# A change to a kernel

A Trainium2 kernel in Tile. Each change is traced through the code before it is run; then its result is given, and at the end why.

## The inputs

From the reference program:

~~~python
D_MODEL = 1024
BATCH = 1
SEQ = 2048
DEPTH = 2
N_A_LAYERS = DEPTH // 2
N_B_LAYERS = DEPTH - N_A_LAYERS
EPS = 1e-6
CHUNK = 128
A_WIDTH = 2 * D_MODEL
A_GROUP_WIDTH = 256
A_GROUPS = A_WIDTH // A_GROUP_WIDTH
HEAD_DIM = 128
DILATED_GROUPS = ((128, 1), (512, 4), (2048, 16))
N_GROUPS = len(DILATED_GROUPS)
Q_HEADS_PER_GROUP = D_MODEL // HEAD_DIM
KV_HEADS_PER_GROUP = 2
Q_PER_KV = Q_HEADS_PER_GROUP // KV_HEADS_PER_GROUP
N_Q_HEADS = N_GROUPS * Q_HEADS_PER_GROUP
N_KV_HEADS = N_GROUPS * KV_HEADS_PER_GROUP
B_WIDTH = Q_HEADS_PER_GROUP * HEAD_DIM
BAND = 128
kernel_name = "yoco_gmlp_dilated_hybrid"
_drawn_inputs = setup_inputs
def setup_inputs(seed: int = 0) -> dict:
    key = jax.random.key(seed)
    ks = jax.random.split(key, 24)
    nrm = lambda k, shape, sc: jax.random.normal(k, shape, jnp.float32) * sc
    D = D_MODEL
    return {
        "x": nrm(ks[0], (BATCH, SEQ, D), 1.0),
        "c": nrm(ks[1], (BATCH, D), 1.0),
        "a_ada_w": nrm(ks[2], (N_A_LAYERS, D, 3 * D), 0.5 * D ** -0.5),
        "a_ada_b": nrm(ks[3], (N_A_LAYERS, 3 * D), 0.01),
        "a_norm_g": 1.0 + nrm(ks[4], (N_A_LAYERS, D), 0.05),
        "a_w_in": nrm(ks[5], (N_A_LAYERS, D, 3 * A_WIDTH), D ** -0.5),
        "a_sgu_g": 1.0 + nrm(ks[6], (N_A_LAYERS, A_WIDTH), 0.05),
        "a_w_spatial": nrm(ks[7], (N_A_LAYERS, A_GROUPS, CHUNK, CHUNK), 0.5 * CHUNK ** -0.5),
        "a_b_spatial": 1.0 + nrm(ks[8], (N_A_LAYERS, A_GROUPS, CHUNK), 0.01),
        "a_w_out": nrm(ks[9], (N_A_LAYERS, A_WIDTH, D), A_WIDTH ** -0.5),
        "kv_ada_w": nrm(ks[10], (D, 2 * D), 0.5 * D ** -0.5),
        "kv_ada_b": nrm(ks[11], (2 * D,), 0.01),
        "kv_norm_g": 1.0 + nrm(ks[12], (D,), 0.05),
        "w_kv": nrm(ks[13], (D, 2 * N_KV_HEADS * HEAD_DIM), D ** -0.5),
        "k_norm_g": 1.0 + nrm(ks[14], (HEAD_DIM,), 0.05),
        "b_ada_w": nrm(ks[15], (N_B_LAYERS, D, 3 * D), 0.5 * D ** -0.5),
        "b_ada_b": nrm(ks[16], (N_B_LAYERS, 3 * D), 0.01),
        "b_norm_g": 1.0 + nrm(ks[17], (N_B_LAYERS, D), 0.05),
        "b_w_in": nrm(ks[18], (N_B_LAYERS, D, N_Q_HEADS * HEAD_DIM + B_WIDTH), D ** -0.5),
        "b_q_norm_g": 1.0 + nrm(ks[19], (N_B_LAYERS, HEAD_DIM), 0.05),
        "b_w_out": nrm(ks[20], (N_B_LAYERS, B_WIDTH, D), B_WIDTH ** -0.5),
    }
def setup_inputs(seed=0):
    import zlib
    import numpy as np
    out = dict(_drawn_inputs(seed))
    spreads = {}
    factors = {'a_ada_b': 8.0,
     'a_norm_g': 5.043,
     'a_sgu_g': 8.0,
     'a_b_spatial': 8.0,
     'kv_ada_b': 8.0,
     'kv_norm_g': 8.0,
     'k_norm_g': 8.0,
     'b_ada_b': 8.0,
     'b_norm_g': 8.0,
     'b_q_norm_g': 8.0}
    for name, (base, spread) in spreads.items():
        noise = np.random.default_rng([zlib.crc32(name.encode()), seed]).standard_normal(out[name].shape)
        drawn = base * np.exp(spread * noise) if base else spread * noise
        out[name] = __import__('jax').numpy.asarray(drawn.astype(out[name].dtype))
    for name, factor in factors.items():
        out[name] = (out[name] * factor).astype(out[name].dtype)
    return out
~~~

## The kernel

This version passes the check below. Parts that the changes do not touch are left out, as marked.

~~~python
from contextlib import ExitStack
import numpy as np
import concourse.bacc as bacc
import concourse.bass as bass
import concourse.tile as tile
from concourse import mybir
from concourse.bass_utils import run_bass_kernel_spmd
from concourse.masks import make_identity
from concourse._compat import with_exitstack
F32 = mybir.dt.float32
F32R = mybir.dt.float32r
AF = mybir.ActivationFunctionType
ALU = mybir.AluOpType
AX = mybir.AxisListType
P = 128
D = 1024
S = 2048
AW = 2048
NQ = 4
TPQ = 4
QT = TPQ * P
NT = S // P
KT = D // P
EPS = 1e-6
NH = 24
DIL = (1, 4, 16)
BIG = 1.0e30
@with_exitstack
def trunk(ctx, tc, out, x, c, a_ada_w, a_ada_b, a_norm_g, a_w_in, a_sgu_g, a_w_spatial,
          a_b_spatial, a_w_out, kv_ada_w, kv_ada_b, kv_norm_g, w_kv, k_norm_g, b_ada_w,
          b_ada_b, b_norm_g, b_w_in, b_q_norm_g, b_w_out, dbg=None):
    nc = tc.nc
    x = x[0]
    out = out[0]
    a_w_in = a_w_in[0]
    a_w_out = a_w_out[0]
    b_w_in = b_w_in[0]
    b_w_out = b_w_out[0]
    cp = ctx.enter_context(tc.tile_pool(name="cp", bufs=1))
    big = ctx.enter_context(tc.tile_pool(name="big", bufs=6))
    wp = ctx.enter_context(tc.tile_pool(name="wp", bufs=8))
    rp = ctx.enter_context(tc.tile_pool(name="rp", bufs=6))
    xp = ctx.enter_context(tc.tile_pool(name="xp", bufs=4))
    ep = ctx.enter_context(tc.tile_pool(name="ep", bufs=6))
    bp = ctx.enter_context(tc.tile_pool(name="bp", bufs=2))
    sp = ctx.enter_context(tc.tile_pool(name="sp", bufs=4))
    tp = ctx.enter_context(tc.tile_pool(name="tp", bufs=8))
    ap_ = ctx.enter_context(tc.tile_pool(name="ap", bufs=2))
    ps = ctx.enter_context(tc.tile_pool(name="ps", bufs=4, space=bass.MemoryType.PSUM))
    dp = ctx.enter_context(tc.tile_pool(name="dp", bufs=1, space=bass.MemoryType.DRAM))
    x1d = dp.tile([S, D], F32, name="x1d")
    kvd = dp.tile([S, 3, 512], F32, name="kvd")
    qd = [dp.tile([S, 2, 520], F32, name=f"qd{g}") for g in range(3)]
    od = [dp.tile([S, D], F32, name=f"od{g}") for g in range(3)]
    std = [dp.tile([S, 16], F32, name=f"std{g}") for g in range(3)]
    zd = dp.tile([S, D], F32, name="zd")
# ... lines 57 to 63 stand in the diff
        for _ in range(n):
            if not fillers:
                return
            g = fillers.pop(0)
            try:
                next(g)
                fillers.append(g)
            except StopIteration:
                pass
    rate = [0, 0]
    def tick(part=1.0):
        rate[1] += rate[0] * part
        n = int(rate[1])
        rate[1] -= n
        fill(n)
    def drain():
        while fillers:
            fill(1)
    def evt(name, dt=F32):
        return ep.tile([P, 512], dt, tag="ev", name=name)
    def pst(name, tag="a"):
        return ps.tile([P, 512], F32, tag=tag, name=name)
    ident = cp.tile([P, P], F32, name="ident")
    make_identity(nc, ident)
    ones = cp.tile([P, 1], F32, name="ones")
    nc.vector.memset(ones, 1.0)
    mhalf = cp.tile([P, 16], F32, name="mhalf")
    nc.vector.memset(mhalf, -0.5)
    def columns(rows, nm):
        vec = evt(f"vec{nm}")
        nc.vector.memset(vec[:, 0:P], 0.0)
        off, o = [], 0
        for r in rows:
            n = r.shape[0] // P
            nc.sync.dma_start(vec[o:o + n, 0:P], r.rearrange("(k p) -> k p", p=P))
            off.append(o)
            o += n
        pv = pst(f"pv{nm}")
        nc.tensor.transpose(pv[:, 0:P], vec[:, 0:P], ident)
        t = cp.tile([P, o], F32, name=f"cols{nm}")
        nc.vector.tensor_copy(t, pv[:, 0:o])
        return [t[:, i:i + r.shape[0] // P] for i, r in zip(off, rows)]
    def load_x(t):
        xt = xp.tile([P, D], F32, tag="xin", name=f"x_{t}")
        nc.sync.dma_start(xt, x[t * P:(t + 1) * P, :])
        return xt
    xts = [load_x(0)]
    c_c, ang_c, aab_c = columns([c[0], a_norm_g[0], a_ada_b[0, 0:2 * D]], "a")
    sc = cp.tile([P, KT], F32, name="sc")
    nc.scalar.activation(sc, c_c, AF.Silu)
    xts += [load_x(t) for t in range(1, TPQ)]
    late = {}
    def late_constants():
        kg, bg, kb, bb, sgu, kn, qn = columns(
            [kv_norm_g, b_norm_g[0], kv_ada_b, b_ada_b[0, 0:2 * D], a_sgu_g[0], k_norm_g,
             b_q_norm_g[0]], "b")
        late.update(kg=kg, bg=bg, kb=kb, bb=bb, sgu=sgu)
        gqk = cp.tile([P, 1], F32, name="gqk")
        nc.vector.tensor_scalar(gqk, kn, qn, float(P) ** -0.5, ALU.mult, ALU.mult)
        b_s = cp.tile([P, 8, P], F32, name="b_s")
        nc.sync.dma_start(b_s, a_b_spatial.rearrange("o g t -> o (g t)").broadcast_to([P, 8 * P])
                          .rearrange("p (g t) -> p g t", g=8))
        late.update(gqk=gqk, b_s=b_s)
    dist = cp.tile([P, 256], F32, name="dist")
    nc.gpsimd.iota(dist, pattern=[[1, 256]], base=-P, channel_multiplier=-1,
                   allow_small_or_imprecise_dtypes=True)
    nc.gpsimd.affine_select(dist, dist, pattern=[[-1, 256]], compare_op=ALU.is_ge,
                            fill=-BIG, base=P, channel_multiplier=1)
    nc.gpsimd.affine_select(dist, dist, pattern=[[1, 256]], compare_op=ALU.is_ge,
                            fill=-BIG, base=0, channel_multiplier=-1)
    slopes = cp.tile([P, NH], F32, name="slopes")
    for h in range(NH):
        nc.gpsimd.memset(slopes[:, h:h + 1], 2.0 ** (-8.0 * (h + 1) / NH) * DIL[h // 8])
    upto = cp.tile([P, P], F32, name="upto")
    nc.gpsimd.memset(upto, 1.0)
    nc.gpsimd.affine_select(upto, upto, pattern=[[1, P]], compare_op=ALU.is_ge, fill=0.0, base=0,
                            channel_multiplier=-1)
    def ada_acc(res, w, c0, nm):
        acc = evt(f"acc_{nm}")
        for k in range(KT):
# ... lines 144 to 159 left out
    def delayed(gen):
        for _ in gen:
            for job in later:
                job[0] -= 1
            while later and later[0][0] <= 0:
                later.pop(0)[1]()
            yield
        while later:
            yield
            later.pop(0)[1]()
    def ada_col(dst, w, c0, bo, nm):
        for h in range(2):
            res = []
            yield from ada_acc(res, w, c0 + h * 512, f"{nm}{h}")
# ... lines 174 to 178 left out
    def ada_affine(dst, w, bo, go, nm):
        yield from ada_col(dst[1], w, 0, bo[:, 0:KT], nm + "sh")
        yield from ada_col(dst[0], w, D, bo[:, KT:2 * KT], nm + "sc")
        later.append([2, lambda: nc.vector.scalar_tensor_tensor(dst[0], dst[0], 1.0, go, ALU.add, ALU.mult)])
    def ada_gate(w, b, i, nm):
        for h in range(2):
            res = []
            cs = slice(h * 512, (h + 1) * 512)
            yield from ada_acc(res, w, 2 * D + h * 512, f"{nm}{h}")
# ... lines 188 to 192 left out
            nc.sync.dma_start(gd[i:i + 1, cs], row)
# ... lines 194 to 202 left out
    def split(hi, lo, src):
        nc.scalar.activation(hi, src, AF.Copy)
        nc.vector.tensor_tensor(lo, src, hi.bitcast(F32), ALU.subtract)
    def wunits(w, k0, n0, nm, nk=KT, ordered=False):
        us = []
        for kk in range(nk):
            u = wp.tile([P, 2, 512], F32R, tag="w", name=f"w_{nm}{kk}")
            raw = rp.tile([P, 512], F32, tag="raw", name=f"raw_{nm}{kk}")
            ld = nc.sync.dma_start(raw, w[(k0 + kk) * P:(k0 + kk + 1) * P, n0:n0 + 512])
            last_ld[0] = ld
            if ordered:
                tc.keep_in_program_order(ld)
            split(u[:, 0, :], u[:, 1, :], raw)
            us.append(u)
        return us
    last_mm, last_ld = [None], [None]
    stores = []
    def store_late(n):
        for s in stores:
            s[0] += 1
        with tc.issue_after(last_ld[0].ins):
            while stores and stores[0][0] >= n:
# ... lines 225 to 228 left out
    def dense(hs, w, n0, nm, evac, early=None, ready=None):
        pts = {}
        for kh, (hh, hl) in enumerate(hs):
            us = wunits(w, kh * KT, n0, f"{nm}_{kh}_") if ready is None else ready
            if len(us) < KT:
                us = us + wunits(w, len(us), n0, f"{nm}_{kh}b_", KT - len(us))
            for pr in range(2):
# ... lines 236 to 238 left out
                for k in range(KT):
                    for t in (2 * pr, 2 * pr + 1):
                        sl = slice(t * P, (t + 1) * P)
                        mm3(pts[t], hh[:, k, sl], hl[:, k, sl], us[k],
# ... lines 243 to 248 left out
                    for t in (2 * pr, 2 * pr + 1):
                        evac(t, pts[t])
    def dense_f(hh, hl, w, n0, nm, evac):
        pts = [pst(f"pd_{nm}_{i}", "d") for i in range(2)]
        for kk in range(0, KT, 4):
            for j in range(0, 4, 2):
                u = wp.tile([P, 2, 2, 256], F32R, tag="w", name=f"w_{nm}{kk + j}")
                raw = rp.tile([P, 2, 256], F32, tag="raw", name=f"raw_{nm}{kk + j}")
                nc.sync.dma_start(
                    raw, w[(kk + j) * P:(kk + j + 2) * P, n0:n0 + 256].rearrange("(k p) n -> p k n", p=P))
                split(u[:, 0], u[:, 1], raw)
                for k in (kk + j, kk + j + 1):
                    for i in range(2):
                        wh = u[:, 0, k % 2, i * P:(i + 1) * P]
                        wl = u[:, 1, k % 2, i * P:(i + 1) * P]
                        nc.tensor.matmul(pts[i], wh, hh[:, k, :], start=k == 0, stop=False)
                        nc.tensor.matmul(pts[i], wh, hl[:, k, :], start=False, stop=False)
                        nc.tensor.matmul(pts[i], wl, hh[:, k, :], start=False, stop=k == KT - 1)
                    tick(0.25)
        for i in range(2):
            evac(i, pts[i])
    def block_of(b):
        return (b_w_in, b * D) if b < 4 else (a_w_in, AW + (b - 4) * D)
    def combine_weights(blocks, where):
        todo = [(b, k) for b in blocks for k in range(4)]
        quads = {}
        def load(i):
            b, k = todo[i]
            w, n0 = block_of(b)
            q = quads[i] = []
            for r in range(2):
                if where == "sums" or where == "both" and i % 2:
                    t = [sum_tile(f"cw{b}{k}{r}{c}")[:, 0:512] for c in range(2)]
                    for c in range(2):
                        nc.sync.dma_start(t[c], w[(4 * r + k) * P:(4 * r + k + 1) * P,
                                                  n0 + c * 512:n0 + (c + 1) * 512])
                else:
                    t = xp.tile([P, 2, 512], F32, tag="xin", name=f"cw{b}{k}{r}")
                    nc.sync.dma_start(t, w[(4 * r + k) * P:(4 * r + k + 1) * P, n0:n0 + D]
                                      .rearrange("p (c n) -> p c n", c=2))
                    t = [t[:, c, :] for c in range(2)]
                q += t
        def combine(i):
            t1, t3, t4, t2 = quads[i]
            e = nc.vector if where == "sums" else nc.gpsimd
            e.tensor_tensor(t1, t3, t1, ALU.subtract)
            e.tensor_tensor(t3, t2, t3, ALU.subtract)
            e.tensor_tensor(t2, t2, t1, ALU.subtract)
            e.tensor_tensor(t4, t4, t2, ALU.subtract)
        def store(i):
            b, k = todo[i]
            t1, t3, t4, t2 = quads.pop(i)
            for j, t in enumerate((t1, t2, t3, t4)):
                nc.sync.dma_start(wt[b][j][k * P:(k + 1) * P, :], t)
            if k == 3:
                combined.add(b)
        for i in range(len(todo) + 2):
            if 0 <= i - 2:
                store(i - 2)
            yield
            if i < len(todo):
                with tc.issue_after(last_ld[0].ins):
                    load(i)
            yield
            if 0 <= i - 1 < len(todo):
                combine(i - 1)
            yield
    combined = set()
    flip = [False]
    jobs, wo = [], {}
    def presplit():
        us, raws = {}, {}
        for i in range(2 * KT + 2):
            if i >= 2:
                nc.sync.dma_start(wod[(i - 2) // KT, (i - 2) % KT], us.pop(i - 2).bitcast(F32))
            if i < 2 * KT:
                n, kk = divmod(i, KT)
                raws[i] = rp.tile([P, 512], F32, tag="raw", name=f"rawo{n}{kk}")
                nc.sync.dma_start(raws[i], b_w_out[kk * P:(kk + 1) * P, n * 512:(n + 1) * 512])
            if 1 <= i <= 2 * KT:
# ... lines 329 to 334 stand in the diff
                q = []
                for r in range(2):
                    t = wp.tile([P, 2, 512], F32, tag="w", name=f"co{h}{k}{r}")
                    nc.sync.dma_start(t, a_w_out[(8 * h + 4 * r + k) * P:(8 * h + 4 * r + k + 1) * P, :]
                                      .rearrange("p (c n) -> p c n", c=2))
                    q += [t[:, c, :] for c in range(2)]
                yield
                yield
                t1, t3, t4, t2 = q
                for o, a, b in ((t1, t3, t1), (t3, t2, t3), (t2, t2, t1), (t4, t4, t2)):
                    nc.vector.tensor_tensor(o, a, b, ALU.subtract)
                yield
                for i, t in enumerate((t1, t2, t3, t4)):
                    u = wp.tile([P, 2, 512], F32R, tag="w", name=f"cs{h}{k}{i}")
# ... lines 349 to 354 stand in the diff
    def y_op(Q, n):
        return big.tile([P, 2, 2, 4, 256], F32R, tag="big", name=f"yo{Q}{n}")
    def y_sums(f):
        nc.vector.tensor_tensor(f["21"], f["21"], f["22"], ALU.add)
        nc.vector.tensor_tensor(f["11"], f["21"], f["11"], ALU.subtract)
# ... lines 360 to 373 stand in the diff
        def product(pts, a, w, first, then, at=None, rows=()):
            for h in range(2):
                us = nxt.pop() if nxt else weights(w, h)
                if h:
                    store_late(0)
                todo = [(k, i) for k in range(4) for i in range(2)]
                if h in rows:
                    todo.sort(key=lambda ki: ki[1])
                for n, (k, i) in enumerate(todo):
                    sl = slice(i * P, (i + 1) * P)
                    mm3(pts[i], ops[a][:, h, 0, k, sl], ops[a][:, h, 1, k, sl], us[k],
                        first and h + k == 0, h == 1 and k == 3, True)
                    if n % 2 == 0:
                        continue
# ... lines 388 to 393 stand in the diff
            ops[n] = y_op(Q, n)
            for h in range(2):
                split(ops[n][:, h, 0], ops[n][:, h, 1], fs[h][src])
        def add(o, p, q):
            for i in range(2):
                nc.vector.tensor_tensor(o[i][:, 0:512], p[i], q[i][:, 0:512], ALU.add)
        def copy(pts, t):
            for i in range(2):
                nc.scalar.activation(t[i][:, 0:512], pts[i], AF.Copy)
            return t
        product(x, "11", "11", True, lambda: weights("21", 0), rows=(1,))
        u = copy(x, [sum_tile(f"ou{Q}{i}") for i in range(2)])
        operand("s4", "12")
        product(x, "12", "21", False, lambda: weights("22", 0), rows=(0, 1))
        for i in range(2):
            evac(i, 0, x[i], None)
        operand("s2", "11")
        product(y, "s4", "22", True, lambda: weights("t2", 0))
        q = copy(y, [sum_tile(f"oq{Q}{i}") for i in range(2)])
        operand("s1", "21")
        for f in fs:
            nc.vector.tensor_tensor(f["11"], f["22"], f["11"], ALU.subtract)
        operand("s3", "11")
        product(x, "s2", "t2", True, lambda: weights("t1", 0))
        add(u, x, u)
        operand("22", "22")
        product(y, "s1", "t1", True, lambda: weights("t3", 0), rows=(1,))
        w = [rp.tile([P, 512], F32, tag="raw", name=f"ow{Q}{i}") for i in range(2)]
        add(w, y, u)
        for i in range(2):
            evac(i, 1, w[i], q[i][:, 0:512])
        product(x, "s3", "t3", True, lambda: weights("t4", 0), hook)
        for i in range(2):
            evac(2 + i, 1, x[i], w[i])
        add(u, x, u)
        product(y, "22", "t4", True, after, rows=(1,))
        for i in range(2):
            evac(2 + i, 0, y[i], u[i][:, 0:512])
        return nxt.pop()
    def load_wo(n, q):
        if q % 2 == 0:
            wo[n, q // 2] = big.tile([P, 4, 2, 512], F32R, tag="big", name=f"wo{n}{q // 2}")
        h = q % 2 * 2
        nc.sync.dma_start(wo[n, q // 2][:, h:h + 2].bitcast(F32), wod[n, 2 * q:2 * q + 2].rearrange("k p t c -> p k t c"))
    def sum_tile(nm):
        return tp.tile([P, 520], F32, tag="st", name=f"st_{nm}")
    def dense_s(ops, b, nm, evac):
        x, y = ([pst(f"pd_{nm}{c}{i}", "d") for i in range(2)] for c in "ab")
        if flip[0]:
            x, y = y, x
        flip[0] = not flip[0]
        w, n0 = block_of(b)
        src = {"11": (w, 0, n0), "21": (w, 4, n0), "22": (w, 4, n0 + 512)}
        src.update({f"t{i + 1}": (wt[b][i], 0, 0) for i in range(4)})
        def product(pts, a, w, first):
            us = wunits(*src[w], f"{nm}{w}_", 4)
            store_late(5)
            hh, hl = ops[a]
            for k in range(4):
                for i in range(2):
                    sl = slice(i * P, (i + 1) * P)
                    mm3(pts[i], hh[:, k, sl], hl[:, k, sl], us[k], first and k == 0, k == 3, True)
                tick(0.2857)
            job = jobs.pop(0) if jobs else None
            if job:
                with tc.issue_after(last_ld[0].ins):
                    job()
        def tmp(n):
            return [sum_tile(f"{nm}{n}{i}") for i in range(2)]
        def add(o, p, q):
            for i in range(2):
                nc.vector.tensor_tensor(o[i][:, 0:512], p[i], q[i][:, 0:512], ALU.add)
        product(x, "11", "11", True)
        u2 = tmp("u")
        for i in range(2):
            nc.scalar.activation(u2[i][:, 0:512], x[i], AF.Copy)
        product(y, "s2", "t2", True)
        add(u2, y, u2)
        product(x, "12", "21", False)
        for i in range(2):
            evac(i, x[i], 0)
        product(y, "s3", "t3", True)
        u3 = tmp("v")
        add(u3, y, u2)
        product(x, "s1", "t1", True)
# ... lines 479 to 481 left out
        product(y, "22", "t4", False)
# ... lines 483 to 490 left out
    def dense_s2(ops, bs, nm, evac, late):
        x, y = ([pst(f"pd_{nm}{c}{i}", "d") for i in range(2)] for c in "ab")
        def product(pts, a, b, w, first):
# ... lines 494 to 496 left out
            us = wunits(*src[w], f"{nm}{b}{w}_", 4)
            store_late(5)
            hh, hl = ops[a]
            for k in range(4):
                for i in range(2):
                    sl = slice(i * P, (i + 1) * P)
                    mm3(pts[i], hh[:, k, sl], hl[:, k, sl], us[k], first and k == 0, k == 3, True)
# ... lines 504 to 521 left out
        product(y, "22", b0, "t4", True)
# ... lines 523 to 529 left out
        product(x, "s2", b0, "t2", True)
# ... lines 531 to 535 left out
        for b in bs:
            if b == b1:
                product(x, "22", b, "t4", True)
                w[b] = copy(x, "w1")
                product(y, "s2", b, "t2", True)
# ... lines 541 to 543 left out
            product(x, "s3", b, "t3", True)
# ... lines 545 to 548 left out
            product(y, "s1", b, "t1", True)
# ... lines 550 to 589 left out
    def norm_T2(xts, pr, hk, keep, nm):
# ... lines 591 to 606 left out
        for k2, pt in zip(range(0, KT, 2), pts):
            hf = keep[pr, k2] = sum_tile(f"{nm}{k2}")[:, 0:512].rearrange("p (k t) -> p k t", k=2)
# ... lines 609 to 612 left out
    def make_ops(ops, keep, nm):
# ... lines 614 to 617 left out
        for j in (0, 2):
            js = slice(j, j + 2)
            r0, r1, h0, h1 = (keep[i, j + 4 * c] for i in range(2) for c in range(2))
# ... lines 621 to 639 left out
    def spatial_weights():
        for g in range(8):
# ... lines 642 to 646 left out
            nc.gpsimd.affine_select(wst[:, g, :], wst[:, g, :], pattern=[[1, P]],
                                    compare_op=ALU.is_ge, fill=0.0, base=0, channel_multiplier=-1)
# ... lines 649 to 672 left out
    def sums_A(Q, hA, m):
# ... lines 674 to 688 left out
        def sums():
# ... lines 690 to 693 left out
            split(*ops["s2"], s["s2"])
        return ops, [sums] + [lambda n=n: split(*ops[n], s[n]) for n in ("s3", "s1", "s4")]
# ... lines 696 to 705 left out
    def begin(aff):
# ... lines 707 to 717 left out
        def load_w(c):
            ws[c] = wp.tile([P, 2, 512], F32, tag="w", name=f"wf{c}")
# ... lines 720 to 739 left out
            s4 = pst(f"pc_a{c}")
            for h in range(2):
                for i in range(2):
                    nc.tensor.matmul(s4[:, 2 * h + i:2 * h + i + 1], accs[c][:, h, i * P:(i + 1) * P],
                                     ones, start=True, stop=True)
            k2 = slice(2 * c, 2 * c + 2)
            nc.vector.tensor_tensor(aff[1][:, k2], s4[:, 0:2], aab_c[:, 2 * c:2 * c + 2], ALU.add)
            nc.vector.tensor_tensor(aff[0][:, k2], s4[:, 2:4], aab_c[:, KT + 2 * c:KT + 2 * c + 2], ALU.add)
            last = nc.vector.scalar_tensor_tensor(aff[0][:, k2], aff[0][:, k2], 1.0,
                                                  ang_c[:, 2 * c:2 * c + 2], ALU.add, ALU.mult)
            for kk in range(2):
                for pr in range(2):
                    k = 2 * c + kk
                    act = nc.scalar.activation(hf[:, k, pr * 256:pr * 256 + 256], pcs[c][pr][:, kk, :],
                                               AF.Identity, scale=aff[0][:, k:k + 1], bias=aff[1][:, k:k + 1])
            ends[:] = [last, act]
            return last
        def high(k):
            nc.scalar.activation(hA[0][:, k, :], hf[:, k, :], AF.Copy)
        def low(k):
            nc.vector.tensor_tensor(hA[1][:, k, :], hf[:, k, :], hA[0][:, k, :].bitcast(F32), ALU.subtract)
        def product(k, t):
            return nc.tensor.matmul(pts[t], hf[:, k, t * P:(t + 1) * P], ws[k // 2][:, k % 2, :],
                                    start=k == 0, stop=k == KT - 1)
        sq = sp.tile([P, 16], F32, tag="sqa", bufs=1, name="sqa0")
        rs = []
        def squares(t):
            j = wp.tile([P, D], F32, tag="w", name=f"sqj_a{t}")
            nc.scalar.activation(j, xts[t], AF.Square, accum_out=sq[:, t:t + 1])
            rs.append(rstd_of(sq[:, t:t + 1], 1, D, f"r_a{t}"))
        def scale(t):
            return nc.vector.tensor_scalar(xts[t], xts[t], rs[t][:, 0:1], None, ALU.mult)
        load_aw(0)
        load_w(0)
        for c in range(1, 4):
            load_aw(c)
            load_w(c)
        for t in range(TPQ):
            squares(t)
        for t in range(3):
            last = scale(t)
        with tc.issue_after(last.ins):
            add(0, 0)
            add(0, 1)
        with tc.issue_after(scale(3).ins):
            for k in range(2, KT):
                last = add(0, k)
        transposes(0)
        with tc.issue_after(last.ins):
            last = affine(0)
        for c in range(4):
            more = c + 1 < 4
            if more:
                transposes(c + 1)
                with tc.issue_after(last.ins):
                    if c:
                        low(2 * c - 2)
                        low(2 * c - 1)
                    for k in range(4 if c else 0, KT):
                        last = add(c + 1, k)
                if c + 2 < 4:
                    with tc.issue_after(last.ins):
                        for k in range(4):
                            last = add(c + 2, k)
            for i, (k, t) in enumerate((k, t) for k in (2 * c, 2 * c + 1) for t in range(TPQ)):
                mm = product(k, t)
                if i == 5 and more:
                    with tc.issue_after(mm.ins), tc.issue_after(last.ins):
                        last = affine(c + 1)
            high(2 * c)
            high(2 * c + 1)
        m, sqv = v_tiles(0)
        ev = v_evac(0, m, sqv, 0)
        for t in range(TPQ):
            ev(t, pts[t])
        for k in range(4, KT):
            low(k)
        return hA, m, sqv, ends
    def layer_A(Q, hA, m, sqv, j0):
        if Q:
# ... lines 820 to 829 stand in the diff
        for j in range(j0, 0 if Q else 4):
            with ExitStack() as behind:
                if Q == 0 and j == 1:
                    for i in ends:
                        behind.enter_context(tc.issue_after(i.ins))
                dense([hA], a_w_in, AW + j * 512, f"v{Q}{j}", v_evac(Q, m, sqv, j))
        for t in range(TPQ):
            nc.vector.tensor_reduce(sqv[t][:, 15:16], sqv[t][:, 0:4], AX.X, ALU.add)
            rv = rstd_of(sqv[t][:, 15:16], 1, AW, f"rv{Q}_{t}")
            for h in range(2):
                nc.vector.tensor_scalar(m[h][:, t, :], m[h][:, t, :], rv[:, 0:1], None, ALU.mult)
        mt = [big.tile([P, KT, QT], F32, tag="big", name=f"mt{Q}_{h}") for h in range(2)]
        def mix(e):
            pm = pst(f"pm{Q}_{e}")
            for t in range(TPQ):
                nc.tensor.matmul(pm[:, t * P:(t + 1) * P], m[e // 8][:, t, (e % 8) * P:(e % 8 + 1) * P],
                                 wst[:, e // 2, :], start=True, stop=True)
            nc.vector.scalar_tensor_tensor(
                mt[e // 8][:, e % 8, :].rearrange("p (c t) -> p c t", t=P),
                pm.rearrange("p (c t) -> p c t", t=P), late["sgu"][:, e:e + 1],
                late["b_s"][:, e // 2, :].unsqueeze(1).broadcast_to([P, TPQ, P]), ALU.mult, ALU.add)
        for j in range(8):
            def ev(i, pt, j=j):
                e = 2 * j + i
                mix(e)
                u = evt(f"u{Q}_{e}")
                nc.scalar.activation(u, pt, AF.Gelu_apprx_tanh)
# ... lines 857 to 863 stand in the diff
        for j in range(8):
            if j % 4 == 0 and not fast:
                yT.append((bigr(f"yh{Q}{j}"), bigr(f"yl{Q}{j}")))
            def ev(i, pt, j=j):
                e = 2 * j + i
                z = evt(f"z{Q}_{e}")
                nc.scalar.activation(z, pt, AF.Silu)
                y = mt[e // 8][:, e % 8, :]
                nc.vector.tensor_tensor(y, y, z, ALU.mult)
                if fast:
                    o_ = yo["12" if e % 8 >= 4 else "11"]
                    split(o_[:, e // 8, 0, e % 4, :], o_[:, e // 8, 1, e % 4, :], y[:, 0:256])
                    if e % 8 == 7:
                        y_sums(fs[e // 8])
                    return
                yh, yl = yT[e // 8]
                nc.scalar.activation(yh[:, e % 8, :], y, AF.Copy)
                nc.vector.tensor_tensor(yl[:, e % 8, :], y, yh[:, e % 8, :].bitcast(F32), ALU.subtract)
            dense_f(*hA, a_w_in, 2 * AW + j * 256, f"z{Q}{j}", ev)
        aside[0] = True
# ... lines 884 to 891 stand in the diff
            nc.sync.dma_start(xt, x[(Q * TPQ + t) * P:(Q * TPQ + t + 1) * P, :])
            xts.append(xt)
        sq1 = [sp.tile([P, 16], F32, tag="sq1", name=f"sq1{Q}_{t}") for t in range(TPQ)]
        hk, hb, keep = [], {}, {}
        def operands():
            hk.extend((bigr(f"hkh{Q}"), bigr(f"hkl{Q}")))
            hb.update(new_ops(f"b{Q}"))
        def done(t, n, tmp):
            s_ = slice(n * 512, (n + 1) * 512)
            nc.vector.tensor_tensor(xts[t][:, s_], xts[t][:, s_], tmp, ALU.add)
            nc.scalar.activation(tmp, xts[t][:, s_], AF.Square, accum_out=sq1[t][:, n:n + 1])
            seen[t] += 1
            if seen[t] == 2:
                tt = Q * TPQ + t
                def store():
                    nc.sync.dma_start(x1d[tt * P:(tt + 1) * P, :], xts[t])
                if fast:
                    stores.append([0, store])
                else:
                    store()
                nc.vector.tensor_tensor(sq1[t][:, 2:3], sq1[t][:, 0:1], sq1[t][:, 1:2], ALU.add)
                r = rstd_of(sq1[t][:, 2:3], 1, D, f"r_b{tt}")
                if fast and t == 0:
                    xn = big.tile([P, TPQ, D], F32, tag="big", name=f"xn{Q}")
                    xs.extend(xn[:, i, :] for i in range(TPQ))
                nc.vector.tensor_scalar(xs[t] if fast else xts[t], xts[t], r[:, 0:1], None, ALU.mult)
        xs = []
        seen = [0] * TPQ
        ahead_kv = None
        first = lambda: norm_T2((xs or xts)[0:2], 0, hk, keep, f"b{Q}_1_")
        if fast:
            gbs = [bcast(gd[0:1, n * 512:(n + 1) * 512], f"ga{Q}{n}") for n in range(2)]
            def ev(t, n, a, b):
                tmp = evt(f"xo{Q}_{n}_{t}")
                if b is not None:
                    nc.vector.tensor_tensor(tmp, a, b, ALU.add)
                nc.vector.tensor_tensor(tmp, a if b is None else tmp, gbs[n], ALU.mult)
                done(t, n, tmp)
            ahead_kv = dense_o(Q, yo, fs, ev, (4, lambda: (operands(), first())),
                               lambda: wunits(w_kv, 0, 1024, f"kv{Q}2_0_", 4))
        else:
            operands()
        for n in range(0 if fast else 2):
            gb = bcast(gd[0:1, n * 512:(n + 1) * 512], f"ga{Q}{n}")
            def ev(t, pt, n=n, gb=gb):
                tmp = evt(f"xo{Q}_{n}_{t}")
                nc.vector.tensor_tensor(tmp, pt, gb, ALU.mult)
                done(t, n, tmp)
            dense(yT, a_w_out, n * 512, f"o{Q}{n}", ev,
                  {(1, 2): first} if n else None)
        return hk, hb, keep, lambda: (norm_T2((xs or xts)[2:4], 1, hk, keep, f"b{Q}_3_"), store_late(0)), ahead_kv
    def head_norm_store(pt, nh, nm):
        w = nh * P
        sq = evt(f"hs_{nm}")
        nc.scalar.activation(sq[:, 0:w], pt[:, 0:w], AF.Square)
        s4 = sp.tile([P, 16], F32, tag="sq", name=f"s4_{nm}")
        nc.vector.tensor_reduce(s4[:, 0:nh], sq[:, 0:w].rearrange("p (h d) -> p h d", d=P),
                                AX.X, ALU.add)
        r = rstd_of(s4[:, 0:nh], nh, P, f"hr_{nm}")
        nc.vector.tensor_tensor(sq[:, 0:w].rearrange("p (h d) -> p h d", d=P),
                                pt[:, 0:w].rearrange("p (h d) -> p h d", d=P),
                                r[:, 0:nh].unsqueeze(2).broadcast_to([P, nh, P]), ALU.mult)
        return sq
    def proj_B(Q, hk, hb, keep, rest, ahead, ready):
        def rows(t):
            return slice((Q * TPQ + t) * P, (Q * TPQ + t + 1) * P)
        def kvs(t, g0, n, part):
            return kvd[rows(t), g0:g0 + n // 2, :].rearrange(
                "p g (h two d) -> p g h two d", h=2, two=2)[:, :, :, part, :]
        def ev0(t, pt):
            kt = head_norm_store(pt, 4, f"k0{Q}_{t}").rearrange("p (g h d) -> p g h d", g=2, h=2)
            for g in range(2):
                nc.sync.dma_start(kvs(t, g, 2, 0)[:, 0], kt[:, g])
        def ev1(t, pt):
            kt = head_norm_store(pt, 2, f"k1{Q}_{t}")
            nc.scalar.activation(kt[:, 256:512], pt[:, 256:512], AF.Copy)
            kt = kt.rearrange("p (g h d) -> p g h d", g=2, h=2)
            nc.sync.dma_start(kvs(t, 2, 2, 0)[:, 0], kt[:, 0])
            nc.sync.dma_start(kvs(t, 0, 2, 1)[:, 0], kt[:, 1])
        def ev2(t, pt):
# ... lines 972 to 978 left out
        def q_block(g):
            def ev(t, src, n):
# ... lines 981 to 994 left out
                stores.append([0, lambda: nc.sync.dma_start(qd[g][rows(t), n, :], src)])
# ... lines 996 to 998 left out
        def z_block(_):
            def ev(t, src, n):
                zt = evt(f"zb{n}{Q}_{t}")
                nc.scalar.activation(zt, src[:, 0:512], AF.Silu)
                nc.sync.dma_start(zd[rows(t), n * 512:(n + 1) * 512], zt)
            dense_s(hb, 3, f"z{Q}b", ev)
        ops = make_ops(hb, keep, f"b{Q}")
        rate[0] = 1.7
        kv_block(2, {(0, 1): lambda: (rest(), fillers.insert(0, ops))}, ready)
        kv_block(1)
        for _ in ops:
# ... lines 1010 to 1012 left out
        while 2 not in combined:
            fill(1)
        q_block(2)
        if Q == NQ - 1:
            fillers.append(attend([(2, b) for b in range(16)], lead=16, skew=2))
            rate[0] = 9.2
# ... lines 1019 to 1057 left out
    def att_kv(g, b):
        prev, nk, _ = geom(g, b)
        pool, tag = (wp, "w") if aside[0] else (xp, "xin")
# ... lines 1061 to 1071 left out
        _, nk, _ = geom(g, b)
# ... lines 1073 to 1098 left out
    def att_2(u):
        g, b, kh = u["id"]
        _, nk, hp = geom(g, b)
        w = nk * P
        u["pr"] = []
        for c in range(nk):
# ... lines 1105 to 1140 left out
            if u["wrap"]:
# ... lines 1142 to 1146 left out
                nc.gpsimd.affine_select(prev, prev, pattern=[[0, hp], [1, P]], compare_op=ALU.is_gt,
                                        fill=0.0, base=0, channel_multiplier=-1)
# ... lines 1149 to 1151 left out
        _, nk, hp = geom(g, b)
# ... lines 1153 to 1183 left out
        _, nk, hp = geom(g, b)
# ... lines 1185 to 1204 left out
    def attend_local(Q, wrap=False, alt=False):
        bs = range(4 * Q, 4 * Q + 4)
        yield from attend([(1, b) for b in bs], wrap, 0, 1 + (wrap or alt), wrap or alt)
# ... lines 1208 to 1211 left out
        yield from attend([(0, b) for b in bs], wrap, 3, 1 + (wrap or alt), wrap or alt)
    def attend(blocks, wrap=False, lead=0, skew=1, alt=False):
        us = [{"id": (g, b, kh), "wrap": wrap and geom(g, b)[1] == 2, "alt": alt and kh == 1}
              for g, b in blocks for kh in range(2)]
        def load(i):
            if i < len(us):
                g, b, kh = us[i]["id"]
                if kh == 0:
                    us[i]["kv"] = us[i + 1]["kv"] = att_kv(g, b)
                us[i]["qt"] = att_q(g, b, kh)
        load(0)
        for _ in range(lead):
            yield
        for i in range(len(us) + 2 + skew):
            for k, st in ((2 + skew, att_4), (1 + skew, att_3), (1, att_2), (0, att_1)):
                if 0 <= i - k < len(us):
                    if k == 0:
                        load(i + 1)
                        if i % 2:
                            us[i]["kT"] = us[i - 1]["kT"]
                    st(us[i - k])
# ... lines 1233 to 1236 left out
    def finish():
# ... lines 1238 to 1240 left out
        def weights(t0, t1):
            ts_ = slice(t0, t1)
# ... lines 1243 to 1264 left out
        def load(t):
            pool, tag = (wp, "w") if t else (xp, "xin")
# ... lines 1267 to 1286 left out
        def first():
            yield from weights(0, NT - TPQ)
# ... lines 1289 to 1293 left out
        def last():
            yield from attend_local(NQ - 1, False, True)
            yield from weights(NT - TPQ, NT)
# ... lines 1297 to 1307 left out
        rate[0] = 2.0
# ... lines 1309 to 1311 left out
        rate[0] = 5.0
# ... lines 1313 to 1346 left out
    def rest_of_ada():
        yield from ada_gate(a_ada_w[0], a_ada_b, 0, "ga")
        yield from ada_affine(affk, kv_ada_w, late["kb"], late["kg"], "k")
        yield from ada_affine(affb, b_ada_w[0], late["bb"], late["bg"], "b")
    def side_work():
        yield from delayed(rest_of_ada())
        yield from combine_weights((2, 1, 0, 3), "both")
# ... lines 1354 to 1357 left out
    rate[0] = 2.2
    for Q in range(NQ):
        if Q > 0:
            fillers.append(attend_local(Q - 1, True))
            rate[0] = 0.0
        hk, hb, keep, rest, ahead_kv = layer_A(Q, hA, m, sqv, 1 if Q == 0 else 0)
# ... lines 1364 to 1367 left out
        def ahead(Q=Q):
            if Q + 1 < NQ:
                fillers.append(make_hA(nxt, Q + 1, affa))
                rate[0] = 0.9
# ... lines 1372 to 1375 left out
        proj_B(Q, hk, hb, keep, rest, ahead, ahead_kv)
# ... lines 1377 to 1380 left out
    for _ in nxt["fin"]:
        pass
_INS = ("x", "c", "a_ada_w", "a_ada_b", "a_norm_g", "a_w_in", "a_sgu_g", "a_w_spatial",
        "a_b_spatial", "a_w_out", "kv_ada_w", "kv_ada_b", "kv_norm_g", "w_kv", "k_norm_g",
# ... lines 1385 to 1398 left out
~~~

## The check

Each version is built for the chip and then run in the instruction-level simulator with its race detector on. The run must end, and the outputs must be finite and agree with the reference within bounds. A version can fail by a data race, a semaphore race, a deadlock, NaN or inf, wrong values, a read of memory that it has not written, or a refusal by the build. The simulator fills memory that was never written with NaN and refuses most reads of bytes that still belong to an earlier tile. Tile gives a tile its slot at its first write; tiles of one tag take their slots in the order in which the code first writes them, while other ready work may be reordered; a deadlock over slots is found when the kernel is built.

## Change 1, to the kernel above

~~~diff
--- before.py
+++ after.py
@@ -57,7 +57,7 @@
     gd = dp.tile([2, D], F32, name="gd")
     wod = dp.tile([2, KT, P, 2, 512], F32, name="wod")
     hd = dp.tile([2, P, KT, 256], F32, name="hd")
-    wtd = dp.tile([2, 4, 4, P, 2, 512], F32, name="wtd")
+    wtd = dp.tile([2, 7, 4, P, 2, 512], F32, name="wtd")
     wt = [[dp.tile([512, 512], F32, name=f"wt{b}_{i}") for i in range(4)] for b in range(6)]
     fillers = []
     def fill(n):
@@ -329,6 +329,7 @@
                 us[i - 1] = wp.tile([P, 2, 512], F32R, tag="w", name=f"wos{i - 1}")
                 split(us[i - 1][:, 0, :], us[i - 1][:, 1, :], raws.pop(i - 1))
             yield
+    made = [False]
     def combine_out():
         for h in range(2):
             for k in range(4):
@@ -349,6 +350,7 @@
                     split(u[:, 0, :], u[:, 1, :], t)
                     yield
                     nc.sync.dma_start(wtd[h, i, k], u.bitcast(F32))
+        made[0] = True
     def y_parts(mt):
         return [{"11": m[:, 0:4, 0:256], "12": m[:, 4:8, 0:256],
                  "21": m[:, 0:4, 256:512], "22": m[:, 4:8, 256:512]} for m in mt]
@@ -360,14 +362,15 @@
         nc.vector.tensor_tensor(f["12"], f["12"], f["11"], ALU.subtract)
     def dense_o(Q, ops, fs, evac, hook, after):
         x, y = ([pst(f"pd_o{Q}{c}{i}", "d") for i in range(2)] for c in "ab")
+        place = {"t1": 0, "t2": 1, "t3": 2, "t4": 3, "11": 4, "21": 5, "22": 6}
         plain = {"11": (0, 0), "21": (4, 0), "22": (4, 512)}
         def weights(w, h):
-            if w in plain:
-                return wunits(a_w_out, 8 * h + plain[w][0], plain[w][1], f"o{Q}{w}{h}_", 4)
+            if Q == 1 and w in plain:
+                return wunits(a_w_out, 8 * h + plain[w][0], plain[w][1], f"o{w}{h}_", 4)
             us = []
             for k in range(4):
                 u = wp.tile([P, 2, 512], F32R, tag="w", name=f"w_o{Q}{w}{h}_{k}")
-                last_ld[0] = nc.sync.dma_start(u.bitcast(F32), wtd[h, int(w[1]) - 1, k])
+                last_ld[0] = nc.sync.dma_start(u.bitcast(F32), wtd[h, place[w], k])
                 us.append(u)
             return us
         nxt = []
@@ -388,6 +391,8 @@
                     if at and at[0] == 4 * h + n // 2:
                         with tc.issue_after(last_mm[0].ins):
                             at[1]()
+                    if Q == 1 and w in plain and (h not in rows or i):
+                        nc.sync.dma_start(wtd[h, place[w], k], us[k].bitcast(F32))
                     tick(0.2857)
             nxt.append(then())
         def operand(n, src):
@@ -820,10 +825,10 @@
             ops, sums = sums_A(Q, hA, m)
             ev = [v_evac(Q, m, sqv, j) for j in range(4)]
             dense_s2(ops, (4, 5), f"v{Q}", lambda b, t, src, n: ev[2 * (b - 4) + n](t, src[:, 0:512]), sums)
-            rate[0] = 4.1 if Q == 1 else 2.75 if Q == 2 else 2.3
+            rate[0] = 4.0 if Q == 1 else 2.75 if Q == 2 else 2.4
             if Q == 1:
                 fillers.append(combine_out())
-            if Q == 1:
+            if Q == 3:
                 fillers.append(ada_gate(b_ada_w[0], b_ada_b, 1, "gb"))
             if Q == 2:
                 fillers.append(presplit())
@@ -857,7 +862,7 @@
                 nc.vector.tensor_tensor(mt[e // 8][:, e % 8, :], mt[e // 8][:, e % 8, :], u, ALU.mult)
             dense_f(*hA, a_w_in, j * 256, f"u{Q}{j}", ev)
         yT, yo = [], {}
-        fast = Q >= 2
+        fast = Q >= 1
         fs = y_parts(mt)
         if fast:
             yo = {n: y_op(Q, n) for n in ("11", "12")}
@@ -884,8 +889,10 @@
         if Q == 0:
             fillers.append(combine_weights((4, 5), "sums"))
             rate[0] = 2.2
+        while fast and not made[0]:
+            fill(1)
         if Q:
-            rate[0] = 2.3 if Q == 1 else 2.3 if Q == 2 else 2.0
+            rate[0] = 2.2 if Q == 1 else 2.3 if Q == 2 else 2.2
         xts = []
         for t in range(TPQ):
             xt = xp.tile([P, D], F32, tag="xin", name=f"xr{Q}_{t}")
~~~

### Trace

1. The diff, hunk by hunk.
   - `wtd` grows from `[2, 4, 4, P, 2, 512]` to `[2, 7, 4, P, 2, 512]` in DRAM.
   - `made = [False]` is new, and `combine_out` sets `made[0] = True` after its loops.
   - `dense_o` gets `place`, mapping t1..t4 to 0..3 and "11", "21", "22" to 4, 5, 6. `weights` uses `wunits` for plain blocks only when Q == 1; otherwise it loads `wtd[h, place[w], k]` into tag "w".
   - `product` gets a DMA store of `us[k]` into `wtd[h, place[w], k]` at Q == 1.
   - The filler rates change, and `ada_gate(... 1, "gb")` moves from Q == 1 to Q == 3.
   - `fast` becomes `Q >= 1`.
   - A loop `while fast and not made[0]: fill(1)` is added, and later rates change.

2. DRAM size and shapes. `wtd` is 2·7·4·128·1024·4 bytes = 29,360,128 bytes, against 24 GiB of HBM per core pair. One entry `wtd[h, j, k]` is [128, 2, 512], and `u.bitcast(F32)` is [128, 2, 512] F32. Both the load and the store are plain same-dtype copies on the sync queue. Legal.

3. Is `made` reachable? `combine_out` is appended at Q == 1 before the u and z loops. `fill(1)` pops a generator, advances it and re-appends it, so every generator in the list progresses until `combine_out` falls off its last loop and sets `made[0]`. At Q = 2 and 3 it is already true. The list cannot be empty with `made` false unless the generator has ended, and ending sets it. The loop terminates at trace time.

4. Are t1..t4 written before they are read at Q == 1? The loop sits before `dense_o`, and `made[0] = True` follows the last `nc.sync.dma_start(wtd[h, i, k], u.bitcast(F32))`. All 32 entries of places 0..3 are traced before the Q == 1 reads, so the dependency on the DRAM tile covers them.

5. Who writes places 4, 5 and 6? Only the new line in `product`: `if Q == 1 and w in plain and (h not in rows or i):`. At Q = 2, `weights("11", 0)` takes the `wtd` branch, because `Q == 1 and w in plain` is false. So Q = 1 must write all of 3 blocks × 2 h × 4 k = 24 entries. The store stands below `if n % 2 == 0: continue`, so the question is which (k, i) pairs reach it.

6. Order without rows. `todo` is (0,0),(0,1),(1,0),(1,1),(2,0),(2,1),(3,0),(3,1). Odd n = 1, 3, 5, 7 gives (0,1),(1,1),(2,1),(3,1). The condition holds since h is not in `rows`, so k = 0..3 are each stored once. This covers "22" (called with no `rows`) for h = 0 and 1, and "11" for h = 0.

7. Order with h in `rows`. `todo.sort(key=lambda ki: ki[1])` is stable and gives (0,0),(1,0),(2,0),(3,0),(0,1),(1,1),(2,1),(3,1).
   - n = 0, 2, 4, 6 hit `continue`. These are (0,0),(2,0),(0,1),(2,1).
   - n = 1: (1,0), i = 0, condition false.
   - n = 3: (3,0), i = 0, condition false.
   - n = 5: (1,1), stored, k = 1.
   - n = 7: (3,1), stored, k = 3.
   
   Thus k = 0 and k = 2 are never stored. The `or i` test would be right for a line reached on every n; here only odd n reaches it.

8. Affected calls. `product(x, "11", "11", True, ..., rows=(1,))` loses k = 0, 2 at h = 1. `product(x, "12", "21", False, ..., rows=(0, 1))` loses k = 0, 2 at both h. The unwritten entries are `wtd[1,4,0]`, `wtd[1,4,2]`, `wtd[0,5,0]`, `wtd[0,5,2]`, `wtd[1,5,0]` and `wtd[1,5,2]`, six of 24.

9. Could another line write those six? `combine_out` writes `wtd[h, i, k]` with i from an enumeration of four tiles, so places 0..3. No other printed line names `wtd`, the left-out ranges inside `product` are none, and Q = 2 has the store disabled. Nothing closes the gap.

10. First read of the gap. At Q = 2, product "11" with h = 0 loads `wtd[0, 4, 0..3]`, all written. For h = 1, `nxt` is empty and `weights("11", 1)` begins with `last_ld[0] = nc.sync.dma_start(u.bitcast(F32), wtd[1, place[w], 0])`, that is `wtd[1, 4, 0]`: 512 KiB of a DRAM tile that no instruction has written. Every schedule performs this read. The bytes are the NaN fill; as the moving operand they would reach `x`, and through `evac` x1.

11. Remaining places, briefly. The store reads `us[k]` in tag "w" (8 slots) beside matmuls that also read it; both are readers, and a later first write of that slot must follow their release. The names `o{w}{h}_` lose Q but are used only at Q == 1, so they do not repeat.

12. The moved `ada_gate(..., 1, "gb")` writes `gd[1:2]`, which the Q = 1..3 `dense_o` does not read: it takes `gd[0:1, ...]`. Its reader and the drain before it lie in the omitted part of the kernel, so that order stays undecided. The Q = 1 `fast` path uses the same tiles as Q = 2 does: `yo`, `fs`, `ops`, `xn`, with hA, m and mt before them. No printed line shows a difference in slots.

13. Weighing. The gap in steps 7 to 10 is certain, independent of schedule. The build has no printed reason to refuse earlier, and values up to Q = 1 use freshly split weights. The forecast is a read of never-written DRAM at Q = 2, entry `wtd[1,4,0]`; if the simulator lets the read through, the same fault would appear as NaN.

Verdict before the run: it reads memory that it has not written, or goes out of bounds (chance of passing: 4 in 100).

### Result

The version produced NaN or inf.

~~~text
NonfiniteError: wtd_105 has 131072 nan elements, 100%
~~~

## Trying a fix

Steps 7 to 10 found it: six entries of `wtd` stay unwritten. The 131072 NaN elements are 128·2·512, exactly one entry `wtd[h, place[w], k]`, wholly unwritten. The store needs one visit per k, so it must stand above `continue` and test `i` alone.

~~~diff
--- before.py
+++ after.py
@@ -387,4 +387,6 @@
                     mm3(pts[i], ops[a][:, h, 0, k, sl], ops[a][:, h, 1, k, sl], us[k],
                         first and h + k == 0, h == 1 and k == 3, True)
+                    if Q == 1 and w in plain and i:
+                        nc.sync.dma_start(wtd[h, place[w], k], us[k].bitcast(F32))
                     if n % 2 == 0:
                         continue
@@ -392,6 +394,4 @@
                         with tc.issue_after(last_mm[0].ins):
                             at[1]()
-                    if Q == 1 and w in plain and (h not in rows or i):
-                        nc.sync.dma_start(wtd[h, place[w], k], us[k].bitcast(F32))
                     tick(0.2857)
             nxt.append(then())
~~~

With `i` equal to 1, both orders of `todo` visit each k once, so 3·2·4 = 24 entries are written before Q = 2. Six more stores read tag "w" tiles already split and precede the next half's loads, so no slot cycle shows. No tile is added. The remaining risk is a later fault the NaN hid, such as the gate moved to Q == 3, whose reader is not printed. Chance of passing: 86 in 100.

The patched version passed the check.

The pass confirms the cure: all 24 entries are now stored before Q = 2 reads them. It was not run on a chip, and the moved `ada_gate` was not tested alone. The try's "must stand above `continue`" is too strong: a loop over `us` straight after it is filled at Q == 1 would also store each k once. No part of the change is given up.

## Why change 1 failed

The rule comes from the code: every block read from `wtd` needs an earlier write. Before the change `dense_o` ran only at Q = 2 and 3 and took the plain blocks each time from the input `a_w_out` through `wunits`, and `wtd` had only the four places that `combine_out` fills for each h and k, so no read depended on which iterations of `product` reach a line. A chip would be harmed too (not run): it would multiply by whatever HBM held.

The trace in hindsight. The cause was reached: step 7 decided it by running the sorted `todo` against the `continue`, and steps 8 to 10 named the six blocks and the first read. Step 13 expected the unwritten read to be reported and gave NaN as the alternative; the message shows the NaN form, so the load was caught by its contents. Steps 6 to 10 hold.

Two side remarks are too broad. Step 12 finds no printed difference in slots, but at Q = 1 `weights` takes `raw` tiles through `wunits`, which the changed code does not do at Q = 2. Step 13 says values up to Q = 1 use freshly split weights, but t1 to t4 are loaded from `wtd` there, from blocks already written, as step 4 showed.

Step 12 left the reader of `gd[1:2]` open; the patched version keeps that move and passes the check, though the reader itself stays unprinted.

To carry over. When a store is added inside a loop with an early `continue` and a reordered work list, enumerate which iterations reach it for each ordering, and compare that set with every block a later pass reads.
